# A change to a kernel

A Trainium2 kernel in raw Bass. Each change is traced through the code before it is run; then its result is given, and at the end why.

## The inputs

From the reference program:

~~~python
D_MODEL = 1024
BATCH = 1
SEQ = 512
DEPTH = 2
HEAD_DIM = 64
N_HEADS = D_MODEL // HEAD_DIM
A_KV_HEADS = 4
CMP_BLOCK = 32
CMP_STRIDE = 16
CMP_HIDDEN = 256
SEL_BLOCK = 64
N_SELECT = 16
WINDOW_A = 512
QUERY_BLOCK = 128
B_KV_HEADS = 2
WINDOW_B = 128
N_A_LAYERS = max(1, DEPTH // 2)
D_FF = 2816
CONV_WIDTH = 3
ROPE_THETA = 10000.0
EPS = 1e-6
NEG = -1e30
FORCE = 1e6
A_SPLIT = [N_HEADS * HEAD_DIM] + [A_KV_HEADS * HEAD_DIM] * 6 + [3 * N_HEADS]
A_IN_COLS = sum(A_SPLIT)
N_EVEN = (DEPTH + 1) // 2
N_ODD = DEPTH // 2
BLOCK = 128
A_HEADS = 8
A_KV_HEADS_2 = 2
A_GROUP = A_HEADS // A_KV_HEADS_2
A_HEAD_DIM = D_MODEL // 16
A_WINDOW = 128
A_WIDTH = A_HEADS * A_HEAD_DIM
A_KV_WIDTH = A_KV_HEADS_2 * A_HEAD_DIM
B_WIDTH = D_MODEL // 2
POOL_WINDOWS = (2, 4, 8, 16)
B_GROUPS = len(POOL_WINDOWS)
B_GROUP_DIM = B_WIDTH // B_GROUPS
EVEN_IN = A_WIDTH + 2 * A_KV_WIDTH + B_WIDTH
C_HEADS = 8
C_NOPE = 64
C_ROPE = 32
C_VDIM = 64
C_Q_RANK = D_MODEL // 4
D_BLOCKS = 8
def setup_inputs(seed=0):
    out = dict(first_inputs(seed))
    for name, value in second_inputs(seed + 1).items():
        if name != "x":
            out[name + "_2"] = value
    return out
def setup_inputs(seed=0):
    import zlib
    import numpy as np
    out = dict(_drawn_inputs(seed))
    spreads = {}
    factors = {'norm_attn': 5.98,
     'kv_norm': 8.0,
     'b_sinks': 13.401,
     'e_norm_mix_2': 4.47,
     'e_sink_2': 8.0,
     'e_pool_scale_2': 4.854,
     'o_norm_mix_2': 10.96,
     'o_g_cq_2': 42.315,
     'o_g_ckv_2': 47.186,
     'o_conv_b_2': 23.68,
     'o_lru_ba_2': 200.0,
     'o_lru_bx_2': 64.0,
     'final_norm_2': 23.195,
     'norm_mlp_2': 7.159}
    for name, (base, spread) in spreads.items():
        noise = np.random.default_rng([zlib.crc32(name.encode()), seed]).standard_normal(out[name].shape)
        drawn = base * np.exp(spread * noise) if base else spread * noise
        out[name] = jnp.asarray(drawn.astype(out[name].dtype))
    for name, factor in factors.items():
        out[name] = (out[name] * factor).astype(out[name].dtype)
    return out
~~~

## The kernel

This version passes the check below. Parts that the changes do not touch are left out, as marked.

~~~python
from contextlib import ExitStack
import numpy as np
import concourse.bass as bass
from concourse import mybir
F32 = mybir.dt.float32
F32R = mybir.dt.float32r
BF16 = mybir.dt.bfloat16
ALU = mybir.AluOpType
ACT = mybir.ActivationFunctionType
AX_X = mybir.AxisListType.X
P = 128
SEQ = 512
QT = SEQ // P
DM = 1024
KD = DM // P
HD = 64
# ... lines 17 to 19 left out
UNIT = 16 * P
# ... lines 21 to 28 left out
MLA_QK = MLA_NOPE + MLA_ROPE
LRU_TILES = 4
LRU_C = 8.0
# ... lines 32 to 84 left out
VEC, VEC_N = vector_columns()
# ... lines 86 to 102 left out
def build_program(nc, d, layers=LAYERS):
    first, n_units = unit_plan(layers)
    L_END = len(layers)
    with ExitStack() as ctx:
# ... lines 107 to 121 left out
        w_raw = [sb(f"w_raw{s}", [P, UNIT]) for s in range(2)]
        w_hi = [sb(f"w_hi{s}", [P, UNIT], F32R) for s in range(2)]
        w_lo = [sb(f"w_lo{s}", [P, UNIT], F32R) for s in range(2)]
        vec = sb("vec", [P, VEC_N])
        cos, sin = sb("cos", [P, SEQ]), sb("sin", [P, SEQ])
        rstd_b = sb("rstd_b", [P, SEQ])
        rstd_t = sb("rstd_t", [P, QT])
        rms_t = sb("rms_t", [P, QT])
        ident = sb("ident", [P, P])
        ident_b = sb("ident_b", [P, P], BF16)
        perm = sb("perm", [P, P])
# ... lines 133 to 138 left out
        ssum = sb("ssum", [P, SEQ])
# ... lines 140 to 143 left out
        lru_c = sb("lru_c", [P, 2, 8])
# ... lines 145 to 153 left out
        lru_work = [gates[:, k // 4, 8 * (k % 4):8 * (k % 4) + 8] for k in range(8)]
# ... lines 155 to 160 left out
        second = overlay(
# ... lines 162 to 171 left out
            size=0, before=half_mid,
        )
        mids = overlay(
            [("mid", [P, 2 * CHUNK, 2, SEQ], F32R)],
            [("cmp_x", [P, 2, 2, NSA_GROUPS, HALF_TOK], F32R)],
            size=2 * half_mid,
# ... lines 178 to 185 left out
        temps = overlay(
# ... lines 187 to 189 left out
             ("silu_a", [P, 2, SEQ], F32), ("ffn_y", [P, 2, SEQ], F32)],
            [("relu_z", [P, 2, 2, SEQ], F32), ("mlp_u", [P, 2, 2, SEQ], F32)],
            [("cmp_f", [P, 2, NSA_GROUPS, HALF_TOK], F32), ("kt", [P, 2, 2, SEQ], F32),
# ... lines 193 to 198 stand in the diff
            size=24 * 1024 + 32,
        )
        prob, prob_t, rope_t, zq = (temps[x] for x in ("prob", "prob_t", "rope_t", "zq"))
# ... lines 202 to 207 stand in the diff
        D = ctx.enter_context(nc.psum_tensor("D", [P, 4, SEQ], F32))
# ... lines 209 to 214 stand in the diff
        w_loaded = [sem("w_loaded0"), sem("w_loaded1")]
        w_high = sem("w_high")
        w_low = sem("w_low")
        w_used = sem("w_used")
        d_free = [sem("d_free0"), sem("d_free1")]
        xg_high = sem("xg_high")
# ... lines 221 to 226 stand in the diff
        ms_done = sem("ms_done")
        rms_done = sem("rms_done")
        rstd_done = sem("rstd_done")
        rstd_x = sem("rstd_x")
        rstd_in = sem("rstd_in")
# ... lines 232 to 273 left out
        lru_abs = sem("lru_abs")
        lru_exp = sem("lru_exp")
# ... lines 276 to 298 left out
        mla_out = sem("mla_out")
        mla_rot = sem("mla_rot")
# ... lines 301 to 307 stand in the diff
        pairs_before = totals(layers, {k: a * b for k, (a, b) in PAIRS.items()})
        rounds_before = totals(layers, {"nsa": 4})
        tiles_before = totals(layers, {"nsa": 8, "swa": 8, "even": 4, "odd": 4})
        qtiles_before = totals(layers, {"nsa": 8, "swa": 8, "even": 4})
        krope_before = totals(layers, {"nsa": 2, "swa": 1, "even": 1})
        v_before = totals(layers, {"swa": 1, "even": 1})
        staged_before = totals(layers, {k: n * PAIRS[k][1] for k, n in STAGES.items()})
        tables_before = totals(layers, {k: 1 for k in ROTARY})
        NAMES = {"nsa": ["norm_attn0"], "swa": ["norm_attn1"], "even": ["e_norm"], "odd": ["o_norm"],
                 "between": ["final1"],
# ... lines 318 to 323 stand in the diff
            return xg[:, k, 0, :], xg[:, k, 1, :]
        def x_kv(k):
# ... lines 326 to 357 left out
        def pair_of(kind, n, i=0):
# ... lines 359 to 362 left out
            if kind == "even":
                return window_pair(n, 3, {0: M_GE, 2: M_LE}, NSA_HEADS, i)
# ... lines 365 to 380 stand in the diff
                    sp.wait_ge(w_low, 2 * i + s - 1)
                    sp.dma_start(w_raw[s][:], d["weights"][2 * i + s]).then_inc(w_loaded[s], 16)
            if total % 2:
                sp.wait_ge(w_low, total - 2)
                sp.dma_start(w_raw[0][:], d["weights"][total - 1]).then_inc(w_loaded[0], 16)
            for t in range(KD // 2):
                sp.wait_ge(out_ready, t + 1)
                sp.dma_start(d["out"][:, 2 * t:2 * t + 2, :], h[:, 2 * t:2 * t + 2, :]).then_inc(out_done, 16)
# ... lines 389 to 395 stand in the diff
                return last
            def unit_arrives(u, i=0):
# ... lines 398 to 402 left out
            def project(u, x, outs=2, ks=KD, i=0, norm=None):
                unit_arrives(u, i)
                s = u % 2
                for o in range(outs):
                    for k in range(ks):
                        if norm is not None and o == 0 and k % 2 == 0:
                            pe.wait_ge(xg_low, 4 * splits_before[norm] + k // 2 + 1)
# ... lines 410 to 416 stand in the diff
                last.then_inc(ms_done, 1)
                pe.wait_ge(rstd_done, norm + 1)
                for t in range(QT):
                    last = nc.tensor.matmul(X[:, 2, span(t)], rstd_t[:, t:t + 1].to_broadcast([P, P]),
                                            ident[:, :], start=True, stop=True)
                last.then_inc(rstd_x, 1)
            def between(l, at):
                norm_sums(l)
            def feed_forward(l, kind, at):
                for name, count in PHASES[kind]:
                    u0 = at[name]
                    if name in INNER[kind]:
                        done = 0
                        if name == "in0":
                            project(u0, x_norm, norm=l)
                            norm_sums(l)
                            project(u0 + 1, x_norm)
                            done = 2
                        with pe.Fori(0, (count - done) // 2) as i:
                            for j in range(2):
                                project(u0 + done + j, x_norm, i=i)
                    else:
                        ks, slot, units = OUTER[kind][name]
                        pe.wait_ge(mid_low, inner_before[l] + units)
                        with pe.Fori(0, 2) as i:
                            for j in range(2):
                                project(u0 + j, x_mid(slot), ks=ks, i=i)
            def scores(kind, n, a, i):
# ... lines 445 to 448 left out
                for o, f in enumerate(halves):
                    last = nc.tensor.matmul(X[:, 2 * par + o, 0:cols], f["q"], f["keys"], start=True,
                                            stop=not f["masks"], skip_group_check=bool(f["masks"]) or f["sink"] is not None)
                for o, f in enumerate(halves):
                    for b, m in f["masks"]:
                        last = nc.tensor.matmul(X[:, 2 * par + o, span(b)], ident_b[:, :], m, start=False, stop=True,
                                                skip_group_check=True)
                if halves[0]["sink"] is not None:
                    for o, f in enumerate(halves):
                        last = nc.tensor.matmul(X[:, 2 * par + o, cols:cols + 1], ones_row[:, :], f["sink"],
# ... lines 459 to 519 left out
            def query_round(kind, l, u0, i):
                for j in range(2):
                    project(u0 + j, x_norm, outs=1, i=i)
                for j in range(2):
                    pe.wait_ge(d_free[(u0 + j) % 2], (u0 + j) // 2 + 1 + i)
                    nc.tensor.matmul(X[:, j, :], perm[:, :], zq[:, j, :], start=True, stop=True).then_inc(q_rot, 1)
# ... lines 526 to 535 left out
            def key_value(l, u, x, norm):
                unit_arrives(u)
                s = u % 2
                for k in range(KD):
                    if k % 2 == 0:
                        pe.wait_ge(xg_low, 4 * splits_before[norm] + k // 2 + 1)
# ... lines 542 to 548 left out
            def key_swap(l, u):
                pe.wait_ge(d_free[u % 2], u // 2 + 1)
                nc.tensor.matmul(X[:, 0, :], perm[:, :], kz2[:, :], start=True, stop=True).then_inc(k_rot, 1)
            def nsa(l, at):
# ... lines 553 to 616 left out
                nc.tensor.matmul(X[:, 0, 0:P], perm[:, :], kcz[:, :], start=True, stop=True).then_inc(cmp_rot, 1)
# ... lines 618 to 646 left out
            def odd(l, at):
# ... lines 648 to 666 left out
                for n, tiles in enumerate(((0, 1), (2,))):
                    pe.wait_ge(lat_sqd, n + 1)
                    for t in range(QT):
                        for k in tiles:
                            last = nc.tensor.matmul(X[:, 3, 4 * n + t:4 * n + t + 1], lat_sq[:, k, span(t)],
# ... lines 672 to 674 left out
                    for t in range(QT):
                        last = nc.tensor.matmul(X[:, n, span(t)], lat_r[:, 4 * n + t:4 * n + t + 1].to_broadcast([P, P]),
                                                ident[:, :], start=True, stop=True)
                    last.then_inc(lat_x, 1)
                nc.tensor.matmul(X[64:96, 2, :], perm_m[64:96, :], kr_z[64:96, :],
# ... lines 680 to 704 left out
                for n in range(4):
                    pe.wait_ge(mla_ready, max(1, n))
                    for j in range(2):
                        last = nc.tensor.matmul(X[64:96, 2 * (n % 2) + j, :], perm_m[64:96, :],
# ... lines 709 to 717 left out
            programs = {"between": between, "nsa": nsa, "swa": swa, "even": even, "odd": odd}
            for l, kind in enumerate(layers):
                if kind in INNER:
                    feed_forward(l, kind, first[l])
                else:
                    programs[kind](l, first[l])
# ... lines 724 to 730 stand in the diff
            def split_high(u, i=0):
                act.wait_ge(w_loaded[u % 2], 16 * (u // 2 + 1 + i))
                if not isinstance(i, int) or u >= 2:
                    act.wait_ge(w_used, u - 1 + 2 * i)
                copy(w_hi[u % 2][:], w_raw[u % 2][:]).then_inc(w_high, 1)
            def used(u, i=0):
                act.wait_ge(w_used, u + 1 + 2 * i)
            def gain_high(l, t):
                if layers[l] == "swa":
                    for j in range(2):
                        copy(mid[:, CHUNK + 2 * t + j, 0, :], h[:, 2 * t + j, :],
                             scale=vec[:, bass.ds(VEC["kv_norm"] + 2 * t + j, 1)])
                for j in range(2):
                    ins = copy(xg[:, 2 * t + j, 0, :], h[:, 2 * t + j, :],
                               scale=vec[:, bass.ds(GAIN[l] + 2 * t + j, 1)])
# ... lines 746 to 754 stand in the diff
                for name, tile in zip(names, (cos, sin)):
# ... lines 756 to 773 stand in the diff
                act.wait_ge(d_free[u % 2], u // 2 + 1 + i)
                for o in range(2):
                    c = tile + o * FFN_TILES + 2 * i
                    ins = nc.scalar.activation(conv_out[:, par, o, :], conv_in[:, par, o, 2:], ACT.Identity,
                                               scale=vec[:, bass.ds(w + c, 1)], bias=vec[:, bass.ds(b + c, 1)])
# ... lines 779 to 783 left out
            def mlp_unit(u, m, slot, i=0):
# ... lines 785 to 788 left out
                nc.scalar.activation(mlp_u[:, par], relu_z[:, par], ACT.Square).then_inc(act_step, 1)
                act.wait_ge(act_step, steps.tick())
                copy(mid[:, bass.ds(slot + 4 * i, 2), 0, :], mlp_u[:, par]).then_inc(mid_high, 1)
            def feed_forward(l, kind, at):
                for name, count in PHASES[kind]:
                    u0 = at[name]
                    if name in INNER[kind]:
                        slot, before = INNER[kind][name]
                        def unit(k, i=0):
                            if kind == "ffn":
                                if not isinstance(i, int) or k + 2 <= count:
                                    split_high(u0 + k + 2, i)
                                ffn_unit(l, u0 + k, conv_before[l] + before + k, slot + k, before + k, i)
                            else:
                                split_high(u0 + k + 1, i)
                                mlp_unit(u0 + k, inner_before[l] + before + k, slot + 2 * k, i)
                        done, tail = 0, 0
                        if kind == "ffn":
                            tail = 2
                            if name != "in0":
                                split_high(u0 + 1)
                        if name == "in0":
                            split_high(u0 + 1)
# ... lines 812 to 814 left out
                            else:
                                mlp_unit(u0, inner_before[l], slot)
# ... lines 817 to 819 left out
                        with act.Fori(0, times) as i:
# ... lines 821 to 861 left out
            def query_round(kind, l, u0, i):
                for j in range(2):
                    split_high(u0 + j + 1, i)
                    used(u0 + j, i)
                    copy(zq[:, j, :], D[:, 2 * ((u0 + j) % 2), :]).then_inc(d_free[(u0 + j) % 2], 1)
                if kind == "nsa":
                    r = rounds_before[l] + i + 1
                    act.wait_ge(c_shifted, r)
                    nc.scalar.activation(c_prob, c_shift, ACT.Exp).then_inc(c_exped, 1)
# ... lines 871 to 873 left out
            def values_out(l, u, bank):
                for t in range(QT):
                    ins = copy(va2[:, t, :, :], D[:, bank, span(t)].rearrange("p (g e) -> p g e", g=2),
                               scale=rstd_t[:, t:t + 1])
# ... lines 878 to 885 left out
            def nsa(l, at):
                load_tables(l)
                u = at["cmp_in"]
                copy(pos_x[:, 0, :], vec[:, VEC["cmp_pos"]:VEC["cmp_pos"] + 64]).then_inc(cmp_high, 1)
# ... lines 890 to 904 left out
                for t in range(QT):
                    s = (u + t // 2) % 2
                    ins = copy(vall[:, t], D[:, 2 * s + t % 2, :].rearrange("p (b g e) -> p b g e", b=2, g=4),
                               scale=rstd_t[:, t:t + 1])
# ... lines 909 to 914 left out
                for t in range(QT):
                    ins = nc.scalar.activation(gates[:, t, :], D[:, 2 * (u % 2), t * 64:t * 64 + 48], ACT.Sigmoid,
                                               scale=rstd_t[:, t:t + 1])
# ... lines 918 to 929 left out
                copy(kcz[:, :], X[:, 2, 0:P]).then_inc(cmp_z, 1)
                act.wait_ge(cmp_out, 2)
                copy(vc_all[:, :, :], X[:, 3, 0:4 * HD].rearrange("p (g e) -> p g e", g=4)).then_inc(cmp_z, 1)
# ... lines 933 to 957 left out
            def odd(l, at):
                load_tables(l, ("cos_m", "sin_m"))
                u = at["xr"]
                for n in range(2):
# ... lines 962 to 965 left out
                    for j in range(2):
                        t = 2 * n + j
                        ins = nc.scalar.activation(lru_x[:, t, :], xr_in[:, j, 2:2 + SEQ], ACT.Identity,
                                                   scale=vec[:, VEC["conv_w"] + 8 + t:VEC["conv_w"] + 9 + t],
# ... lines 970 to 980 left out
                for batch in range(2):
# ... lines 982 to 999 left out
                    for m in range(4):
# ... lines 1001 to 1005 left out
                        nc.scalar.activation(lru_w[:, 2 * m, :], lru_ri[:, m, 0, :], ACT.Exp, scale=lru_c[:, 0, c:c + 1])
                        nc.scalar.activation(lru_w[:, 2 * m + 1, :], lru_ri[:, m, 0, :], ACT.Tanh,
                                             scale=lru_c[:, 1, c:c + 1]).then_inc(lru_decay, 1)
# ... lines 1009 to 1015 left out
                split_high(at["cq"] + 1)
                act.wait_ge(d_free[at["cq"] % 2], at["cq"] // 2 + 1)
                nc.scalar.activation(lat_sq[:, 0:2, :], lat[:, 0:2, :], ACT.Square).then_inc(lat_sqd, 1)
                split_high(at["ckv"] + 1)
                act.wait_ge(d_free[at["ckv"] % 2], at["ckv"] // 2 + 1)
                nc.scalar.activation(lat_sq[:, 2, :], lat[:, 2, :], ACT.Square).then_inc(lat_sqd, 1)
                for n in range(2):
                    act.wait_ge(lat_ms, n + 1)
                    rms(lat_r[:, 4 * n:4 * n + 4], X[:, 3, 4 * n:4 * n + 4], P * (2 - n)).then_inc(lat_rms, 1)
# ... lines 1025 to 1029 left out
                split_high(u + 1)
                for head in range(MLA_HEADS):
# ... lines 1032 to 1035 left out
                    ins = copy(mla_q[0:MLA_QK, head, :], D[0:MLA_QK, 2 * (u % 2) + head % 2, :],
                               scale=float(MLA_QK) ** -0.5)
                    ins.then_inc(mla_z if head < 7 else d_free[u % 2], 1)
                u = at["ukv"]
                split_high(u + 1)
# ... lines 1041 to 1053 left out
                for head in range(MLA_HEADS):
                    ins = copy(mla_k[64:96, head, :], kr_z[64:96, :])
                ins.then_inc(kr_in, 1)
# ... lines 1057 to 1076 stand in the diff
                dve.wait_ge(dve_step, steps.tick())
            def f(ap):
                return ap.bitcast(F32)
            def low(out, x, high):
                return nc.vector.tensor_tensor(out, x, f(high), ALU.subtract)
            def split_low(u, i=0):
                dve.wait_ge(w_high, u + 1 + 2 * i)
                low(w_lo[u % 2][:], w_raw[u % 2][:], w_hi[u % 2][:]).then_inc(w_low, 1)
            def used(u, i=0):
                dve.wait_ge(w_used, u + 1 + 2 * i)
            def by_rstd(shape):
                return rstd_b[:, :].unsqueeze(1).to_broadcast(shape)
            def gain_low(l, t):
                dve.wait_ge(xg_high, 4 * splits_before[l] + 1 + t)
                if layers[l] == "swa":
                    for j in range(2):
                        nc.vector.scalar_tensor_tensor(
                            mid[:, CHUNK + 2 * t + j, 1, :], h[:, 2 * t + j, :],
                            vec[:, bass.ds(VEC["kv_norm"] + 2 * t + j, 1)],
                            f(mid[:, CHUNK + 2 * t + j, 0, :]), ALU.mult, ALU.subtract)
                for j in range(2):
                    ins = nc.vector.scalar_tensor_tensor(
                        xg[:, 2 * t + j, 1, :], h[:, 2 * t + j, :], vec[:, bass.ds(GAIN[l] + 2 * t + j, 1)],
                        f(xg[:, 2 * t + j, 0, :]), ALU.mult, ALU.subtract)
                ins.then_inc(xg_low, 1)
            def rstd(norm):
                dve.wait_ge(rms_done, norm + 1)
                nc.vector.reciprocal(rstd_t[:, :], rms_t[:, :]).then_inc(rstd_done, 1)
            def residual(u, t, i=0):
                used(u, i)
# ... lines 1107 to 1134 stand in the diff
                nc.vector.tensor_tensor(conv_in[:, par, :, 2:], D[:, 2 * s:2 * s + 2, :],
                                        by_rstd([P, 2, SEQ]), ALU.mult).then_inc(d_free[s], 1)
                if ahead:
                    split_low(u + 2, i)
                dve.wait_ge(conv_tap, n + 1 + 2 * i)
                for tap in (1, 0):
                    for o in range(2):
                        c = VEC[f"ffn_w{nth[l]}"] + 44 * tap + tile + o * FFN_TILES + 2 * i
                        out = conv_out[:, par, o, :]
                        ins = nc.vector.scalar_tensor_tensor(out, conv_in[:, par, o, tap:tap + SEQ],
                                                             vec[:, bass.ds(c, 1)], out, ALU.mult, ALU.add)
                    if tap == 1:
                        link(ins)
# ... lines 1148 to 1161 left out
            def feed_forward(l, kind, at):
                if kind == "ffn":
                    nc.vector.memset(conv_in[:, :, :, 0:2], 0.0)
                for name, count in PHASES[kind]:
                    u0 = at[name]
                    if name in INNER[kind]:
                        _, before = INNER[kind][name]
                        def unit(k, i=0, split=True):
                            if split and kind != "ffn":
                                split_low(u0 + k + 1, i)
                            if kind == "ffn":
                                ffn_unit(l, u0 + k, conv_before[l] + before + k, inner_before[l] + before + k,
                                         before + k, not isinstance(i, int) or k + 2 <= count, i)
                            else:
                                mlp_unit(u0 + k, inner_before[l] + before + k, i)
                        done, tail = 0, 0
                        if kind == "ffn":
                            tail = 2
                            if name != "in0":
                                split_low(u0 + 1)
# ... lines 1182 to 1188 stand in the diff
                        times = (count - done - tail) // 2
                        with dve.Fori(0, times) as i:
                            steps.enter(i, 2 if kind == "ffn" else 0)
# ... lines 1192 to 1196 left out
                    elif name != LAST_PHASE[kind]:
                        with dve.Fori(0, 2) as i:
                            for j in range(2):
                                split_low(u0 + j + 1, i)
                                residual(u0 + j, 2 * i + j, i)
# ... lines 1202 to 1208 stand in the diff
                count, a0 = PAIRS[kind][0], pairs_before[l]
                more = i * count
                per_tile = count // (4 if kind == "odd" else 2)
                for s in range(count + 4):
                    if s < count:
# ... lines 1214 to 1218 left out
                        nc.vector.tensor_reduce(neg_max[:, c:c + 2], X[:, c:c + 2, 0:width], AX_X, ALU.max,
                                                negate=True).then_inc(maxed, 1)
                    if 0 <= s - 1 < count:
# ... lines 1222 to 1225 left out
                        link(nc.vector.reciprocal(inv_sum[:, c:c + 2], row_sum[:, c:c + 2]))
# ... lines 1227 to 1246 left out
            def query_round(kind, l, u0, i):
                for j in range(2):
                    split_low(u0 + j + 1, i)
                for j in range(2):
                    dve.wait_ge(q_rot, qtiles_before[l] + 1 + j + 2 * i)
                    scale = HD ** -0.5
                    nc.vector.scalar_tensor_tensor(rope_t[:, 0, :], zq[:, j, :], scale, cos[:, :], ALU.mult, ALU.mult)
                    link(nc.vector.scalar_tensor_tensor(rope_t[:, 1, :], X[:, j, :], scale, sin[:, :],
# ... lines 1255 to 1358 left out
            def even(l, at):
# ... lines 1360 to 1365 left out
                for n in range(2):
# ... lines 1367 to 1375 left out
                    for j in range(2):
# ... lines 1377 to 1379 left out
                        while step < window:
                            length -= step
                            out = pool_s[:, k, 0:length]
                            link(nc.vector.tensor_tensor(out, sums[:, 0:length], sums[:, step:step + length], ALU.add))
# ... lines 1384 to 1386 left out
                        link(nc.vector.tensor_tensor(pool_s[:, k, 0:SEQ], sums[:, start:start + SEQ],
# ... lines 1388 to 1395 left out
                split_low(u + 1)
                dve.wait_ge(yb_high, 1)
                for g in range(4):
                    c = VEC["pool_scale"] + g
                    ins = nc.vector.scalar_tensor_tensor(mid[:, 4 + g, 1, :], X[:, g, :], vec[:, c:c + 1],
                                                         f(mid[:, 4 + g, 0, :]), ALU.mult, ALU.subtract)
                ins.then_inc(d_free[u % 2], 1)
                with dve.Fori(0, 2) as i:
# ... lines 1404 to 1407 left out
            def recurrence(l, at):
                work = lru_w[:, 8, :]
                for n in range(8):
                    t, way, m = n // 2, n % 2, n % 4
                    if m == 0:
                        for k in range(4):
                            a, th, b = lru_w[:, 2 * k, :], lru_w[:, 2 * k + 1, :], lru_ri[:, k, 1, :]
                            dve.wait_ge(lru_decay, n + k + 1)
                            link(nc.vector.tensor_tensor(work, a, a, ALU.mult))
                            nc.vector.scalar_tensor_tensor(th, work, 1.0, th, ALU.add, ALU.mult).then_inc(lru_square, 1)
                            link(nc.vector.tensor_tensor(b, b, lru_x[:, (n + k) // 2, :], ALU.mult))
                    a, root, b = lru_w[:, 2 * m, :], lru_w[:, 2 * m + 1, :], lru_ri[:, m, 1, :]
                    dve.wait_ge(lru_root, n + 1)
                    link(nc.vector.tensor_tensor(b, b, root, ALU.mult))
# ... lines 1422 to 1425 left out
                    if way:
                        dve.wait_ge(lru_used, n + 1)
                        link(nc.vector.tensor_tensor(work, lru_ri[:, m - 1, 0, :], lru_ri[:, m, 0, :], ALU.add))
                        nc.vector.tensor_tensor(lru_x[:, t, :], work, lru_g[:, t, :], ALU.mult).then_inc(yd_done, 1)
            def odd(l, at):
                nc.vector.memset(xr_in[:, :, 0:2], 0.0)
                nc.vector.memset(xr_in[:, :, SEQ + 2:], 0.0)
                for n in range(2):
                    u = at["xr"] + n
# ... lines 1435 to 1441 stand in the diff
                                            by_rstd([P, 2, SEQ]), ALU.mult).then_inc(d_free[s], 1)
                    dve.wait_ge(lru_tap, n + 1)
                    for tap in (0, 1, 3):
                        for j in range(2):
                            t = 2 * n + j
                            c = VEC["conv_w"] + 4 * tap + t
                            ins = nc.vector.scalar_tensor_tensor(lru_x[:, t, :], xr_in[:, j, tap:tap + SEQ],
                                                                 vec[:, c:c + 1], lru_x[:, t, :], ALU.mult, ALU.add)
                        if tap < 3:
                            link(ins)
# ... lines 1452 to 1456 left out
                for n in range(2):
                    u = at["xg"] + n
                    split_low(u + 1)
# ... lines 1460 to 1465 left out
                split_low(at["lru"] + 1)
# ... lines 1467 to 1471 left out
                split_low(at["cq"] + 1)
# ... lines 1473 to 1477 left out
                split_low(at["ckv"] + 1)
# ... lines 1479 to 1481 left out
                nc.vector.tensor_tensor(lat[:, 2, :], D[:, 2 * s, :], rstd_b[:, :], ALU.mult)
                nc.vector.tensor_tensor(kr_z[64:96, :], D[64:96, 2 * s + 1, :], rstd_b[64:96, :],
                                        ALU.mult).then_inc(d_free[s], 1)
                for n, (tiles, gain) in enumerate((((0, 1), VEC["g_cq"]), ((2,), VEC["g_ckv"]))):
                    r = lat_r[:, 4 * n:4 * n + 4]
                    dve.wait_ge(lat_rms, n + 1)
                    nc.vector.reciprocal(r, r).then_inc(lat_rstd, 1)
                    dve.wait_ge(lat_x, n + 1)
                    for k, tile in enumerate(tiles):
                        ins = nc.vector.scalar_tensor_tensor(lat[:, tile, :], lat[:, tile, :],
                                                             vec[:, gain + k:gain + k + 1], X[:, n, :],
# ... lines 1493 to 1501 left out
                link(nc.vector.tensor_tensor(mla_t[r, 1, 0, :], X[r, 2, :], sin[r, :], ALU.mult))
                nc.vector.tensor_tensor(kr_z[r, :], mla_t[r, 0, 0, :], mla_t[r, 1, 0, :], ALU.add).then_inc(mla_ready, 1)
                dve.wait_ge(mla_ready, 1)
                split_low(at["uq"] + 1)
                split_low(at["ukv"] + 1)
                for n in range(4):
# ... lines 1508 to 1511 left out
                    link(nc.vector.tensor_tensor(mla_t[r, 1], X[r, 2 * (n % 2):2 * (n % 2) + 2, :],
                                                 sin[r, :].unsqueeze(1).to_broadcast(two), ALU.mult))
                    nc.vector.tensor_tensor(q, mla_t[r, 0], mla_t[r, 1], ALU.add).then_inc(mla_ready, 1)
# ... lines 1515 to 1553 stand in the diff
                pool.wait_ge(pool_step, steps.tick())
            def add_squares(t):
                link(nc.gpsimd.tensor_tensor(sq[:, :], h[:, t, :], h[:, t, :], ALU.mult))
                return nc.gpsimd.tensor_tensor(ssum[:, :], ssum[:, :], sq[:, :], ALU.add)
            def squares_of_last_phase(l):
                u0 = last_units(l)
                pool.wait_ge(ms_done, l + 1)
                link(nc.gpsimd.memset(ssum[:, :], 0.0))
                with pool.Fori(0, 2) as i:
                    steps.enter(i, 8)
                    for j in range(2):
                        pool.wait_ge(d_free[(u0 + j) % 2], (u0 + j) // 2 + 1 + i)
                        for k in range(2):
                            link(add_squares(4 * i + 2 * j + k))
                    steps.leave(2)
                nc.gpsimd.tensor_scalar(ssum[:, :], ssum[:, :], 1.0, None, ALU.mult).then_inc(sq_done, 1)
# ... lines 1570 to 1586 left out
                    nc.gpsimd.tensor_copy(out, in_).then_inc(staged, 1)
            def rounds(kind, l):
                stage(kind, l, 0)
# ... lines 1590 to 1608 stand in the diff
                        if name not in INNER[kind]:
                            continue
                        slot, before = INNER[kind][name]
                        with pool.Fori(0, count // 2) as i:
# ... lines 1613 to 1616 left out
                elif kind != "odd":
# ... lines 1618 to 1620 left out
                        pool.wait_ge(cmp_z, 2)
                        pool.wait_ge(gate_ready, 1)
# ... lines 1623 to 1629 stand in the diff
    units = []
    def add(*parts):
# ... lines 1632 to 1637 left out
    def add_out(w, ks=KD):
# ... lines 1639 to 1643 left out
    for kind in layers:
        if kind == "nsa":
            w = x["a_w_in"][0]
            q, kc, vc, ks, vs, kw, vw, gl = np.split(w, np.cumsum([DM] + [256] * 6), axis=1)
            for part in (kc, vc, ks, kw):
                add(unit_of(part, 2, KD))
# ... lines 1650 to 1659 left out
            for t in range(8):
                add(unit_of(q[:, t * P:(t + 1) * P], 1, KD))
            add_out(x["a_w_out"][0])
        elif kind == "swa":
            w = x["b_w_kv"]
            add(unit_of(w[:, :P], 1, KD), moving(w[:, P:]))
            for t in range(8):
                add(unit_of(x["b_w_q"][0][:, t * P:(t + 1) * P], 1, KD))
            add_out(x["b_w_out"][0])
        elif kind == "even":
            w = x["e_w_in_2"][0]
            add(unit_of(w[:, 512:640], 1, KD), moving(w[:, 640:768]))
            for n in range(2):
                add(unit_of(w[:, 768 + 256 * n:1024 + 256 * n], 2, KD))
            add(*x["e_w_pool_2"][0])
            for t in range(4):
                add(unit_of(w[:, t * P:(t + 1) * P], 1, KD))
# ... lines 1677 to 1793 left out
def lay_out(x, layers=LAYERS):
# ... lines 1795 to 1816 left out
~~~

## The check

Each version is built for the chip and then run in the instruction-level simulator with its race detector on. The run must end, and the outputs must be finite and agree with the reference within bounds. A version can fail by a data race, a semaphore race, a deadlock, NaN or inf, wrong values, a read of memory that it has not written, or a refusal by the build. The simulator fills memory that was never written with NaN and refuses most reads of bytes that still belong to an earlier tile.

## Change 1, to the kernel above

~~~diff
--- before.py
+++ after.py
@@ -193,6 +193,7 @@
              ("hid", [P, 2, 2, P], F32), ("kcz", [P, P], F32), ("kct", [P, 2, P], F32)],
             [("lru_w", [P, 9, SEQ], F32), ("xg_z", [P, 2, SEQ], F32)],
             [("xr_in", [P, 2, SEQ + 4], F32)],
+            [("sq_all", [P, KD, SEQ], F32)],
             [("mla_t", [P, 2, 2, SEQ], F32), ("lat_sq", [P, 3, SEQ], F32), ("kr_z", [P, SEQ], F32),
              ("lat", [P, 3, SEQ], F32)],
             [("p_", [P, 2, 2, SEQ], F32), ("pt_", [P, 2, 2, SEQ], F32), ("mla_v", [P, QT, MLA_HEADS, HD], F32)],
@@ -202,6 +203,7 @@
         conv_in, conv_out, silu_a, ffn_y = (temps[x] for x in ("conv_in", "conv_out", "silu_a", "ffn_y"))
         relu_z, mlp_u = temps["relu_z"], temps["mlp_u"]
         cmp_f, kt, hid, kcz, kct = (temps[x] for x in ("cmp_f", "kt", "hid", "kcz", "kct"))
+        sq_all = temps["sq_all"]
         xr_in, xg_z, lru_w = (temps[x] for x in ("xr_in", "xg_z", "lru_w"))
         mla_t, lat_sq, kr_z, lat, mla_v = (temps[x] for x in ("mla_t", "lat_sq", "kr_z", "lat", "mla_v"))
         c_shift, c_prob, c_prob_t = rope_t[:, 0, :], rope_t[:, 1, :], zq[:, 0, :]
@@ -209,6 +211,8 @@
         X = ctx.enter_context(nc.psum_tensor("X", [P, 4, SEQ], F32))
         def sem(name):
             return ctx.enter_context(nc.semaphore(name))
+        vec_in = sem("vec_in")
+        x_in = [sem(f"x_in{t}") for t in range(4)]
         consts_in = sem("consts_in")
         tables_in = sem("tables_in")
         counts_in = sem("counts_in")
@@ -221,6 +225,8 @@
         xg_low = sem("xg_low")
         h_scaled = sem("h_scaled")
         sq_done = sem("sq_done")
+        squared = sem("squared")
+        sums_in = sem("sums_in")
         pool_step = sem("pool_step")
         dve_step = sem("dve_step")
         act_step = sem("act_step")
@@ -301,7 +307,7 @@
         mla_ready = sem("mla_ready")
         kr_in = sem("kr_in")
         block = ctx.enter_context(nc.Block())
-        N_CONST = 2 + 15
+        N_CONST = 14
         splits_before = totals(layers, {kind: 1 for kind in PHASES if kind != "between"})
         inner_before = totals(layers, {"ffn": FFN_TILES, "mlp": MLP_TILES // 2})
         conv_before = totals(layers, {"ffn": FFN_TILES})
@@ -318,6 +324,9 @@
                  "ffn": ["norm_ffn0", "norm_ffn1"], "mlp": ["norm_mlp0", "norm_mlp1"]}
         nth = [layers[:l].count(kind) for l, kind in enumerate(layers)]
         GAIN = [VEC[NAMES[kind][nth[l]]] for l, kind in enumerate(layers)] + [VEC["final"]]
+        def wide_norm(norm):
+            return norm in (0, L_END) or layers[norm] == "between" or layers[norm - 1] == "between"
+        wide_before = [sum(wide_norm(m) for m in range(n)) for n in range(L_END + 1)]
         def last_units(l):
             return first[l][LAST_PHASE[layers[l]]]
         def x_norm(k):
@@ -365,16 +374,17 @@
             return mla_pair(n)
         @block.sync
         def _(sp):
-            for t in range(2):
-                sp.dma_start(h[:, 4 * t:4 * t + 4, :], d["x"][:, 4 * t:4 * t + 4, :]).then_inc(consts_in, 16)
-            for name, tile in (("vec", vec), ("ident", ident), ("ident_b", ident_b), ("perm", perm),
+            sp.dma_start(vec[:], d["vec"]).then_inc(vec_in, 16)
+            sp.dma_start(w_raw[0][:], d["weights"][0]).then_inc(w_loaded[0], 16)
+            for t in range(4):
+                sp.dma_start(h[:, 2 * t:2 * t + 2, :], d["x"][:, 2 * t:2 * t + 2, :]).then_inc(x_in[t], 16)
+            sp.dma_start(w_raw[1][:], d["weights"][1]).then_inc(w_loaded[1], 16)
+            for name, tile in (("ident", ident), ("ident_b", ident_b), ("perm", perm),
                                ("perm_m", perm_m), ("masks", masks), ("ones_col", ones_col),
                                ("ones_row", ones_row), ("sinks", sinks), ("w2k", w2k), ("w2v", w2v),
                                ("cos_c", cos_c), ("sin_c", sin_c), ("mask_c", mask_c), ("has_cmp", has_cmp),
                                ):
                 sp.dma_start(tile[:], d[name]).then_inc(consts_in, 16)
-            for s in range(2):
-                sp.dma_start(w_raw[s][:], d["weights"][s]).then_inc(w_loaded[s], 16)
             total = n_units + 1
             with sp.Fori(1, total // 2) as i:
                 for s in range(2):
@@ -389,7 +399,6 @@
             sp.wait_ge(out_done, 16 * (KD // 2))
         @block.tensor
         def _(pe):
-            pe.wait_ge(consts_in, 16 * N_CONST)
             def product(out, w, x, start, stop):
                 for k, (a, b) in enumerate(((0, 0), (0, 1), (1, 0))):
                     last = nc.tensor.matmul(out, w[a], x[b], start=start and k == 0, stop=stop and k == 2)
@@ -410,7 +419,12 @@
                         last = product(D[:, 2 * s + o, :], columns(s, (o * ks + k) * P), x(k), k == 0, k == ks - 1)
                 last.then_inc(w_used, 1)
             def norm_sums(norm):
-                pe.wait_ge(sq_done, norm + 1)
+                if norm == 0:
+                    pe.wait_ge(consts_in, 16 * N_CONST)
+                if wide_norm(norm):
+                    pe.wait_ge(sums_in, wide_before[norm] + 1)
+                else:
+                    pe.wait_ge(sq_done, norm - wide_before[norm] + 1)
                 for t in range(QT):
                     last = nc.tensor.matmul(X[:, 3, t:t + 1], ssum[:, span(t)], ones_col[:, :],
                                             start=True, stop=True)
@@ -724,7 +738,7 @@
             norm_sums(L_END)
         @block.scalar
         def _(act):
-            act.wait_ge(consts_in, 16 * N_CONST)
+            act.wait_ge(vec_in, 16)
             steps = Steps()
             def copy(out, in_, **more):
                 return nc.scalar.activation(out, in_, ACT.Copy, **more)
@@ -746,9 +760,14 @@
                 ins.then_inc(xg_high, 1)
             def rms(out, sums, n):
                 return nc.scalar.activation(out, sums, ACT.Sqrt, scale=1.0 / n, bias=vec[:, VEC["eps"]:VEC["eps"] + 1])
+            def square(t):
+                nc.scalar.activation(sq_all[:, 2 * t:2 * t + 2, :], h[:, 2 * t:2 * t + 2, :],
+                                     ACT.Square).then_inc(squared, 1)
             def rstd_copy(norm):
                 act.wait_ge(ms_done, norm + 1)
                 rms(rms_t[:, :], X[:, 3, 0:QT], DM).then_inc(rms_done, 1)
+                if norm == L_END or layers[norm] == "between":
+                    return
                 act.wait_ge(rstd_x, norm + 1)
                 copy(rstd_b[:, :], X[:, 2, :]).then_inc(rstd_in, 1)
             def load_tables(l, names=("cos", "sin")):
@@ -756,18 +775,24 @@
                     act.dma_start(tile[:], d[name]).then_inc(tables_in, 16)
             def last_phase(l):
                 u0 = last_units(l)
-                with act.Fori(0, 2) as i:
-                    for j in range(2):
-                        split_high(u0 + j + 1, i)
-                        if l + 1 < L_END and layers[l + 1] != "between":
+                if l + 1 < L_END and layers[l + 1] != "between":
+                    with act.Fori(0, 2) as i:
+                        for j in range(2):
+                            split_high(u0 + j + 1, i)
                             act.wait_ge(d_free[(u0 + j) % 2], (u0 + j) // 2 + 1 + i)
                             gain_high(l + 1, 2 * i + j)
+                    return
+                for n in range(4):
+                    split_high(u0 + n + 1)
+                    act.wait_ge(d_free[(u0 + n) % 2], (u0 + n) // 2 + 1)
+                    square(n)
             def between(l, at):
                 rstd_copy(l)
                 for t in range(KD // 2):
                     act.wait_ge(h_scaled, t + 1)
                     if l + 1 < L_END:
                         gain_high(l + 1, t)
+                        square(t)
             def ffn_unit(l, u, f, slot, tile, i=0):
                 par = f % 2
                 w, b = VEC[f"ffn_w{nth[l]}"] + 88, VEC[f"ffn_b{nth[l]}"]
@@ -1057,20 +1082,23 @@
                 attend("odd", l, 0)
                 last_phase(l)
             split_high(0)
-            act.wait_ge(lru_abs, 1)
-            nc.scalar.activation(lru_work[1], lru_work[0], ACT.Exp, scale=-1.0).then_inc(lru_exp, 1)
             for t in range(KD // 2):
+                act.wait_ge(x_in[t], 16)
                 gain_high(0, t)
+            for t in range(KD // 2):
+                square(t)
             programs = {"between": between, "nsa": nsa, "swa": swa, "even": even, "odd": odd}
             for l, kind in enumerate(layers):
                 if kind in INNER:
                     feed_forward(l, kind, first[l])
                 else:
                     programs[kind](l, first[l])
+                if l == 0:
+                    act.wait_ge(lru_abs, 1)
+                    nc.scalar.activation(lru_work[1], lru_work[0], ACT.Exp, scale=-1.0).then_inc(lru_exp, 1)
             rstd_copy(L_END)
         @block.vector
         def _(dve):
-            dve.wait_ge(consts_in, 16 * N_CONST)
             steps = Steps()
             def link(ins):
                 ins.then_inc(dve_step, 1)
@@ -1107,28 +1135,42 @@
                 s = u % 2
                 tiles = h[:, bass.ds(2 * t, 2), :]
                 nc.vector.tensor_tensor(tiles, D[:, 2 * s:2 * s + 2, :], tiles, ALU.add).then_inc(d_free[s], 1)
+            def sum_squares(norm, t):
+                dve.wait_ge(squared, 4 * wide_before[norm] + t + 1)
+                if t == 0:
+                    return
+                link(nc.vector.tensor_tensor(sq_all[:, 0:2, :], sq_all[:, 0:2, :], sq_all[:, 2 * t:2 * t + 2, :], ALU.add))
+                if t == 3:
+                    nc.vector.tensor_tensor(ssum[:, :], sq_all[:, 0, :], sq_all[:, 1, :], ALU.add).then_inc(sums_in, 1)
             def last_phase(l):
                 u0 = last_units(l)
-                with dve.Fori(0, 2) as i:
-                    for j in range(2):
-                        split_low(u0 + j + 1, i)
-                        residual(u0 + j, 2 * i + j, i)
-                        if l + 1 < L_END and layers[l + 1] != "between":
-                            gain_low(l + 1, 2 * i + j)
+                ahead = 1
+                for n in range(4):
+                    if n + ahead <= 4:
+                        split_low(u0 + n + ahead)
+                    if wide_norm(l + 1) and n:
+                        sum_squares(l + 1, n - 1)
+                    residual(u0 + n, n)
+                    if l + 1 < L_END and layers[l + 1] != "between":
+                        gain_low(l + 1, n)
+                if wide_norm(l + 1):
+                    sum_squares(l + 1, 3)
             def scale_h(l, t):
                 for k in (2 * t, 2 * t + 1):
                     c = GAIN[l] + k
-                    ins = nc.vector.scalar_tensor_tensor(h[:, k, :], h[:, k, :], vec[:, c:c + 1], rstd_b[:, :],
+                    ins = nc.vector.scalar_tensor_tensor(h[:, k, :], h[:, k, :], vec[:, c:c + 1], X[:, 2, :],
                                                          ALU.mult, ALU.mult)
                 return ins
             def between(l, at):
                 rstd(l)
-                dve.wait_ge(rstd_in, l + 1)
+                dve.wait_ge(rstd_x, l + 1)
                 for t in range(KD // 2):
                     scale_h(l, t).then_inc(h_scaled, 1)
                 if l + 1 < L_END:
                     for t in range(KD // 2):
                         gain_low(l + 1, t)
+                    for t in range(KD // 2):
+                        sum_squares(l + 1, t)
             def ffn_unit(l, u, n, m, tile, ahead, i=0):
                 par, s = n % 2, u % 2
                 used(u, i)
@@ -1182,7 +1224,7 @@
                         if name == "in0":
                             split_low(u0 + 1)
                             rstd(l)
-                            dve.wait_ge(rstd_in, l + 1)
+                            dve.wait_ge(rstd_in, splits_before[l] + 1)
                             unit(0, split=False)
                             unit(1)
                             done = 2
@@ -1202,7 +1244,7 @@
                 last_phase(l)
             def scale_tables(l):
                 dve.wait_ge(tables_in, 32 * (tables_before[l] + 1))
-                dve.wait_ge(rstd_in, l + 1)
+                dve.wait_ge(rstd_in, splits_before[l] + 1)
                 nc.vector.tensor_tensor(cos[:, :], cos[:, :], rstd_b[:, :], ALU.mult)
                 link(nc.vector.tensor_tensor(sin[:, :], sin[:, :], rstd_b[:, :], ALU.mult))
             def attend(kind, l, i):
@@ -1435,7 +1477,7 @@
                     split_low(u + 1)
                     if n == 0:
                         rstd(l)
-                        dve.wait_ge(rstd_in, l + 1)
+                        dve.wait_ge(rstd_in, splits_before[l] + 1)
                     used(u)
                     s = u % 2
                     nc.vector.tensor_tensor(xr_in[:, :, 2:2 + SEQ], D[:, 2 * s:2 * s + 2, :],
@@ -1515,39 +1557,44 @@
                     dve.wait_ge(mla_ready, n + 2)
                 attend("odd", l, 0)
                 last_phase(l)
-            lam = vec[:, VEC["lru_lam"]:VEC["lru_lam"] + 8]
-            minus, plus = lru_c[:, 0, :], lru_c[:, 1, :]
-            size, e, s2, z, z2, p, top, rest = lru_work
-            nc.vector.scalar_tensor_tensor(size, lam, -1.0, lam, ALU.mult, ALU.max).then_inc(lru_abs, 1)
+            def lru_constants():
+                lam = vec[:, VEC["lru_lam"]:VEC["lru_lam"] + 8]
+                minus, plus = lru_c[:, 0, :], lru_c[:, 1, :]
+                size, e, s2, z, z2, p, top, rest = lru_work
+                nc.vector.scalar_tensor_tensor(size, lam, -1.0, lam, ALU.mult, ALU.max).then_inc(lru_abs, 1)
+                nc.vector.tensor_scalar(top, lam, -1.0, 0.0, ALU.mult, ALU.max)
+                dve.wait_ge(lru_exp, 1)
+                link(nc.vector.tensor_scalar(s2, e, 2.0, None, ALU.add))
+                link(nc.vector.reciprocal(rest, s2))
+                link(nc.vector.tensor_tensor(z, e, rest, ALU.mult))
+                link(nc.vector.tensor_tensor(z2, z, z, ALU.mult))
+                link(nc.vector.tensor_scalar(p, z2, 1.0 / 17, None, ALU.mult))
+                for k in range(15, 1, -2):
+                    link(nc.vector.scalar_tensor_tensor(p, p, 1.0 / k, z2, ALU.add, ALU.mult))
+                link(nc.vector.scalar_tensor_tensor(p, p, 1.0, z, ALU.add, ALU.mult))
+                link(nc.vector.scalar_tensor_tensor(p, p, 2.0, top, ALU.mult, ALU.add))
+                nc.vector.tensor_scalar(minus, p, -LRU_C, None, ALU.mult)
+                link(nc.vector.tensor_scalar(plus, p, LRU_C, None, ALU.mult))
             split_low(0)
             for t in range(KD // 2):
                 gain_low(0, t)
-            nc.vector.tensor_scalar(top, lam, -1.0, 0.0, ALU.mult, ALU.max)
-            dve.wait_ge(lru_exp, 1)
-            link(nc.vector.tensor_scalar(s2, e, 2.0, None, ALU.add))
-            link(nc.vector.reciprocal(rest, s2))
-            link(nc.vector.tensor_tensor(z, e, rest, ALU.mult))
-            link(nc.vector.tensor_tensor(z2, z, z, ALU.mult))
-            link(nc.vector.tensor_scalar(p, z2, 1.0 / 17, None, ALU.mult))
-            for k in range(15, 1, -2):
-                link(nc.vector.scalar_tensor_tensor(p, p, 1.0 / k, z2, ALU.add, ALU.mult))
-            link(nc.vector.scalar_tensor_tensor(p, p, 1.0, z, ALU.add, ALU.mult))
-            link(nc.vector.scalar_tensor_tensor(p, p, 2.0, top, ALU.mult, ALU.add))
-            nc.vector.tensor_scalar(minus, p, -LRU_C, None, ALU.mult)
-            link(nc.vector.tensor_scalar(plus, p, LRU_C, None, ALU.mult))
+            for t in range(KD // 2):
+                sum_squares(0, t)
+            dve.wait_ge(consts_in, 16 * N_CONST)
             programs = {"between": between, "nsa": nsa, "swa": swa, "even": even, "odd": odd}
             for l, kind in enumerate(layers):
                 if kind in INNER:
                     feed_forward(l, kind, first[l])
                 else:
                     programs[kind](l, first[l])
+                if l == 0:
+                    lru_constants()
             rstd(L_END)
-            dve.wait_ge(rstd_in, L_END + 1)
+            dve.wait_ge(rstd_x, L_END + 1)
             for t in range(KD // 2):
                 scale_h(L_END, t).then_inc(out_ready, 1)
         @block.gpsimd
         def _(pool):
-            pool.wait_ge(consts_in, 16 * N_CONST)
             steps = Steps()
             def link(ins):
                 ins.then_inc(pool_step, 1)
@@ -1590,19 +1637,9 @@
                 with pool.Fori(0, PAIRS[kind][1] - 1) as i:
                     pool.wait_ge(pv_done, pairs_before[l] + PAIRS[kind][0] * (i + 1))
                     stage(kind, l, i + 1)
-            link(nc.gpsimd.memset(ssum[:, :], 0.0))
-            for t in range(KD):
-                link(add_squares(t))
-            nc.gpsimd.tensor_scalar(ssum[:, :], ssum[:, :], 1.0, None, ALU.mult).then_inc(sq_done, 1)
             for l, kind in enumerate(layers):
                 at = first[l]
                 if kind == "between":
-                    pool.wait_ge(ms_done, l + 1)
-                    link(nc.gpsimd.memset(ssum[:, :], 0.0))
-                    for t in range(KD):
-                        pool.wait_ge(h_scaled, t // 2 + 1)
-                        link(add_squares(t))
-                    nc.gpsimd.tensor_scalar(ssum[:, :], ssum[:, :], 1.0, None, ALU.mult).then_inc(sq_done, 1)
                     continue
                 if kind in INNER:
                     for name, count in PHASES[kind]:
@@ -1623,7 +1660,8 @@
                     else:
                         pool.wait_ge(v_ready, v_before[l + 1])
                     rounds(kind, l)
-                squares_of_last_phase(l)
+                if not wide_norm(l + 1):
+                    squares_of_last_phase(l)
 def unit_of(w, outs, ks):
     return w.reshape(ks, P, outs, P).transpose(1, 2, 0, 3).reshape(P, outs * ks * P)
 def pack_weights(x, layers):
~~~

### Trace

1. The hunks in order.
- `temps` gains `("sq_all", [P, KD, SEQ], F32)` as its own alternative.
- The name `sq_all` is bound.
- Semaphores `vec_in`, `x_in[0..3]`, `squared` and `sums_in` are added.
- `N_CONST` goes from 17 to 14.
- `wide_norm` and `wide_before` are added.
- SP: new load order, with h in four pieces.
- PE: the opening constants wait moves into `norm_sums(0)`; wide norms wait on `sums_in`, others on a rebased `sq_done`.
- ACT: opens on `vec_in`; `square` is new; `rstd_copy` skips the `rstd_b` copy for between and final norms; `last_phase` unrolls on the wide path; the lru Exp moves after layer 0.
- DVE: opening wait moved; `sum_squares` is new; `last_phase` is unrolled; `scale_h` reads `X[:, 2, :]`; `rstd_in` waits are rebased; `lru_constants` runs after layer 0.
- Pool: the opening wait, the initial sums and the between sums go; `squares_of_last_phase` runs only when the next norm is not wide.

2. Space and operands. `sq_all` takes 8·512·4 = 16384 bytes per partition. It is an alternative inside 24·1024+32 = 24608, so the overlay need not grow. ACT squares SBUF to SBUF over 2·512 elements. DVE adds have SBUF operands starting at partition 0. `scale_h` has one PSUM tensor (`X[:, 2, :]`), one SBUF tensor and a pointer scalar; the Trainium skill's PSUM page allows VectorE one tensor input from PSUM. Legal.

3. Constants. The list holds ident, ident_b, perm, perm_m, masks, ones_col, ones_row, sinks, w2k, w2v, cos_c, sin_c, mask_c, has_cmp: 14. Waits ask for 224, the full total, so no partial DMA count can satisfy them. `x_in[t]` has one DMA each. `w_loaded[0]` and `w_loaded[1]` get one opening DMA each, and later loads wait on `w_low` as before.

4. Does DVE read `vec`, h or `w_raw` unloaded? `split_low(0)` waits `w_high` 1, raised by an ACT copy issued after `w_loaded[0]` reached 16. `gain_low(0, t)` waits `xg_high` t+1, raised after ACT passed `vec_in` and `x_in[t]`. Its completion carries the order. Closed.

5. Does PE touch constants early? The printed `project` and `key_value` use weights and xg; `norm_sums(0)` waits 224 before `ones_col` and `ident`. The opening of PE's `nsa` is left out, so its position relative to `norm_sums` cannot be read. DVE takes the full constants wait before layer 0. Pool's printed `nsa` waits are `cmp_z` 2 and `gate_ready` 1; both lie after rstd work, which follows `norm_sums(0)`. ACT's first printed acts in `nsa` are table DMAs and a copy from `vec`, which is loaded.

6. Wide indices. The exact `LAYERS` is left out; the names indicate nsa, ffn, swa, ffn, between, even, mlp, odd, mlp, so L_END = 9. Wide norms are 0, 4, 5, 9, with `wide_before` 0, 1, 2, 3. ACT raises `squared` four times at the start (4), in layer 3 (8), in between (12) and in layer 8 (16). DVE waits 1..4, 5..8, 9..12, 13..16. `sums_in` waits are 1, 2, 3, 4, matched by four final adds. Indexing `layers[norm]` at L_END is short-circuited by `norm in (0, L_END)`.

7. `sq_done`. Pool raises it for norms 1, 2, 3, 6, 7, 8. PE waits: norm 1 gives 1−1+1 = 1; norm 3 gives 3−1+1 = 3; norm 6 gives 6−3+1 = 4; norm 8 gives 6. Each matches its ordinal.

8. `rstd_in`. ACT now raises it only for non-between layers. `splits_before[l] + 1` gives 1 for layer 0, 4 for layer 3, 5 for layer 5 (five non-between norms: 0, 1, 2, 3, 5) and 7 for layer 7. Every printed wait is rebased or replaced by `rstd_x` l+1, which PE raises for every norm.

9. Unrolled last phase, u0 = first unit. For n = 0: ACT `split_high(u0+1)`, waits `d_free` for u0; DVE `split_low(u0+1)`, residual raises it; ACT squares. For n = 1: ACT `split_high(u0+2)` waits `w_used` u0+1, which PE gives; DVE splits, then `sum_squares(l+1, 0)` waits a square that ACT issued before that split. For n = 3: DVE `split_low(u0+4)`, sums n = 2, residual 3; after the loop it waits for square 3. ACT never needs a DVE act that stands behind the sum it feeds. The old pair (j, i) gave unit wait u0+j+1+2i, equal to u0+n+1. No cycle. `ahead` is 1, so all four splits remain, one unit past the last layer included (`total = n_units + 1`).

10. `sum_squares` data. t = 0 only waits; t = 1, 2, 3 add pairs into `sq_all[:, 0:2, :]`. Each add ends in `link`, which waits for completion, so the next read-after-write holds, as the skill's VectorE page demands of one engine. The last add writes all 512 columns of `ssum`: all eight h tiles are included once.

11. Does `square` overwrite live temps? In layers 3 and 8 ACT first waits for u0's residual. That follows `used(u0)`, and PE started u0 only after `pe.wait_ge(mid_low, inner_before[l] + units)`, so the inner products from `ffn_y` or `mlp_u` are finished. In between, ACT has passed `ms_done`, which needs the previous `sums_in`, so norm 4's reads of `sq_all` are over.

12. Does a later writer hit `sq_all` before DVE has read it? DVE's own later writes over those bytes follow its `rms_done` wait, which lies behind `sums_in` and `ms_done`. In `nsa` and `even`, PE may project once `xg_low` is complete, before `sum_squares` ends, so an early ACT write into temps would race. The printed ACT copy into `pos_x` is not one of the names bound from temps, nor is `kz2`. `kcz` and `zq` come after rstd work, ordered behind `sums_in`. Some copies in those openings are left out; the printed ones close.

13. `ssum` handover. DVE writing it for norm 4 follows DVE's `rms_done` wait for norm 3, behind `ms_done`. Norm 5 has the same chain through norm 4. Pool's memset for norm 1 waits `ms_done` 1, and for norm 6 `ms_done` 6. No reader remains.

14. PSUM bank 2 of X. For between, `norm_sums` writes bank 3, ACT reads it, then PE writes bank 2 and raises `rstd_x`. ACT returns before touching bank 2, so DVE is alone there. PE's next printed write to bank 2 needs `rstd_done` 6, raised by DVE after `scale_h`; its bank 3 write needs `sums_in` 3, also after. No collision. `scale_h` overwrites h only after all four squares completed.

15. The lru block. `lru_work` lives in `gates`, live in layer 0. DVE now writes it after layer 0's last residual, whose output projection depends on attention built from the gates. ACT reaches `lru_abs` after its own `last_phase`, DVE raises it unconditionally, then waits `lru_exp`: no cycle. The earlier placement would have been overwritten harmlessly; `lru_c` is still ready before `odd`. `top` is finished many linked steps before use.

16. Pool's removed work. `h_scaled` keeps ACT as waiter; Pool's next use in `even` waits `v_ready` for that layer. `pool_step` ticks disappear along with their increments.

17. Weighing. No printed line yields a fault. The riskiest new access is ACT's write of `sq_all` over shared temps, closed by `act.wait_ge(d_free[(u0 + n) % 2], (u0 + n) // 2 + 1)`, and its reads by DVE closed by the `sums_in` wait ahead of `ms_done`. Residual doubt lies in left-out openings of `nsa` and `even`. The forecast is a pass.

Verdict before the run: it passes the check (chance of passing: 87 in 100).

### Result

The version passed the check. It also gave the right result on a Trainium2 chip.

## Why change 1 passed

A near version deadlocked:

~~~text
DeadlockException: Deadlock detected!
simulate(): machine quiescent with 9 timeline(s) still parked — deadlock:
  Core 0: DVE waits for ACT, ACT waits for DVE.
  The program has branches, so an instruction said to be still to come may never run.
  Core 0: DVE is stuck at I-11440 (TensorTensor, kernel.py:1248): rstd_in (Sem128) is 5 and must be >= 6. ACT I-8798 (Activation, kernel.py:744) would add 1, but comes 101 instructions after I-8538, where ACT is stuck; 2 more instructions would add to it.
[cut]
~~~

From that version to this one:

~~~diff
--- before.py
+++ after.py
@@ -1225,5 +1225,5 @@
                             split_low(u0 + 1)
                             rstd(l)
-                            dve.wait_ge(rstd_in, l + 1)
+                            dve.wait_ge(rstd_in, splits_before[l] + 1)
                             unit(0, split=False)
                             unit(1)
@@ -1245,5 +1245,5 @@
             def scale_tables(l):
                 dve.wait_ge(tables_in, 32 * (tables_before[l] + 1))
-                dve.wait_ge(rstd_in, l + 1)
+                dve.wait_ge(rstd_in, splits_before[l] + 1)
                 nc.vector.tensor_tensor(cos[:, :], cos[:, :], rstd_b[:, :], ALU.mult)
                 link(nc.vector.tensor_tensor(sin[:, :], sin[:, :], rstd_b[:, :], ALU.mult))
@@ -1478,5 +1478,5 @@
                     if n == 0:
                         rstd(l)
-                        dve.wait_ge(rstd_in, l + 1)
+                        dve.wait_ge(rstd_in, splits_before[l] + 1)
                     used(u)
                     s = u % 2
~~~

The easiest thing to break was the `rstd_in` count. `rstd_copy` now returns before its `rstd_b` copy when `layers[norm] == "between"`, so norm 4 adds nothing. With the layer order inferred as nsa, ffn, swa, ffn, between, even, mlp, odd, mlp, the adds are 4 after layer 3, still 4 after layer 4, and 5 at layer 5. `dve.wait_ge(rstd_in, splits_before[l] + 1)` skips "between" in the same way and asks for 4+1 = 5 at layer 5.

The near version kept `l + 1` in `scale_tables`, which asks for 6 there. Its message says exactly this: "rstd_in (Sem128) is 5 and must be >= 6", at a DVE TensorTensor. The next add, I-8798, stands behind ACT's wait at I-8538, and ACT waits for DVE. That closes the cycle; what I-8538 waits for is not printed. One add to come and 2 more match layers 6, 7 and 8.

The two other hunks carry the same excess: layer 6 would ask 7 of 6 adds, layer 7 would ask 8 of 7 (not run). In layers 0 to 3 both formulas agree. The rule, that a wait may count only adds issued before anything depending on the waiter, comes from the code and the message.

The trace in hindsight. The forecast was right. Step 8 decided it: 1, 4, 5 and 7 for layers 0, 3, 5 and 7 recount correctly, and it named the rebased waits as the ones that must skip the between norm. The wide ordinals of step 6, the `sq_done` ordinals of step 7, the 14 constants (224) and the 16384 bytes also recount. Step 6 inferred `LAYERS`; the message's 5 against 6, with three adds to come, supports it. Steps 5 and 12 rested on left-out openings of `nsa` and `even`; the pass under the race detector settles these for the simulator. The correct result on the chip shows no harm in the run made.

To carry over. When a change makes one kind of layer stop incrementing a semaphore, recount every wait on it at the first layer after the skipped one, and check that the wait's index skips the same layers as the increment.
